# A change to a kernel

A Trainium2 kernel in raw Bass. Each change is traced through the code before it is run; then its result is given, and at the end why.

## The inputs

From the reference program:

~~~python
D_MODEL = 1024
BATCH = 1
SEQ = 256
DEPTH = 2
DEC_BATCH = 8
DEC_SEQ = 4
PAST_LEN = 256
PAGE_SIZE = 128
HEAD_DIM = 64
H_A = 8
H_B = 8
MIX_W_EVEN = (H_A + H_B) * HEAD_DIM
DIL_PATTERNS = ((128, 1), (512, 4), (2048, 16))
WINDOW_MAX = 2048
DIL_Q_BLOCK = 64
SB_Q_BLOCK = 128
SB_BIAS_INIT = -6.0
H_C = 4
DK_C = 128
DV_C = 128
H_D = 16
P_D = 64
N_D = 64
G_D = 4
D_INNER_D = H_D * P_D
CONV_W = 4
CONV_DIM = D_INNER_D + 2 * G_D * N_D
MIX_W_ODD = H_C * DV_C + D_INNER_D
IN_W_ODD = 2 * H_C * DK_C + 2 * H_C * DV_C + D_INNER_D + CONV_DIM + H_D
CHUNK = 64
D_FF = 2816
N_EXPERTS = 8
TOP_K = 2
D_FF_E = 3584
N_EVEN = (DEPTH + 1) // 2
N_ODD = DEPTH // 2
EPS = 1e-6
kernel_name = 'hybrid_dilated_stickbreak_hgrn2_mamba2_step'
~~~

The reference program's inputs, by name, type and shape:

~~~text
x_prompt: float32 [1, 256, 1024]
x_sample: float32 [8, 4, 1024]
cache_win_k: float32 [8, 1, 256, 8, 64]
cache_win_v: float32 [8, 1, 256, 8, 64]
cache_sb_k: float32 [20, 1, 128, 8, 64]
cache_sb_v: float32 [20, 1, 128, 8, 64]
page_table: int32 [8, 2]
state_hgrn: float32 [8, 1, 4, 128, 128]
state_ssm: float32 [8, 1, 16, 64, 64]
state_conv: float32 [8, 1, 3, 1536]
norm_mix_even: float32 [1, 1024]
w_in_even: float32 [1, 1024, 3072]
w_out_even: float32 [1, 1024, 1024]
sb_bias: float32 [1, 8]
norm_ffn_even: float32 [1, 1024]
w1_ffn: float32 [1, 1024, 2816]
w3_ffn: float32 [1, 1024, 2816]
w2_ffn: float32 [1, 2816, 1024]
norm_mix_odd: float32 [1, 1024]
w_in_odd: float32 [1, 1024, 4624]
hgrn_lb_logits: float32 [2, 512]
hgrn_gain: float32 [1, 512]
conv_w: float32 [1, 4, 1536]
conv_b: float32 [1, 1536]
dt_bias: float32 [1, 16]
a_log: float32 [1, 16]
d_skip: float32 [1, 16]
ssm_gain: float32 [1, 1024]
w_out_odd: float32 [1, 1536, 1024]
norm_ffn_odd: float32 [1, 1024]
w_router: float32 [1, 1024, 8]
we1: float32 [1, 8, 1024, 3584]
we3: float32 [1, 8, 1024, 3584]
we2: float32 [1, 8, 3584, 1024]
norm_final: float32 [1024]
~~~

## The kernel

This version passes the check below. Parts that the changes do not touch are left out, as marked.

~~~python
from contextlib import ExitStack
import concourse.bass as bass
import numpy as np
from concourse import mybir
F32 = mybir.dt.float32
F32R = mybir.dt.float32r
I32 = mybir.dt.int32
ALU = mybir.AluOpType
ACT = mybir.ActivationFunctionType
AX = mybir.AxisListType.X
P = 128
D = 1024
DC = D // P
# ... lines 14 to 16 left out
T = TP + TS
# ... lines 18 to 27 left out
NE = 8
# ... lines 29 to 48 left out
VEC = {"norm_mix_even": 0, "norm_ffn_even": 8, "norm_mix_odd": 16, "norm_ffn_odd": 24, "norm_final": 32,
       "hgrn_lb_logits": 40, "hgrn_gain": 48, "ssm_gain": 52, "conv_w": 60, "conv_b": 108}
NVEC = 120
CC = 12
WARM = 5
def shape_constants():
    p = np.arange(P)
    c = {}
    c["ident"] = np.eye(P)
# ... lines 58 to 92 left out
    core = {k: np.asarray(v, np.float32) for k, v in c.items()}
# ... lines 94 to 127 left out
    at, out = 0, {}
# ... lines 129 to 135 left out
    def up(self, by=1):
        self.total += by
        return self.sem, by
    def at(self, n):
        assert self.base + n > 0
        return self.sem, self.base + n
    def all(self):
        return self.sem, self.total
class Kernel:
    def __init__(self, nc, ctx, ins, outs, core, attn):
# ... lines 146 to 150 left out
        self.ps = ctx.enter_context(nc.psum_tensor("ps", [P, 8, 512], F32))
        self.residual = self.sb(ctx, "residual", [P, DC, T])
        self.act = self.sb(ctx, "act", [P, DC, T])
        self.core = self.sb(ctx, "core", [P, self.core_n])
        self.vec = self.sb(ctx, "vec", [P, NVEC])
        self.ones_wide = self.sb(ctx, "ones_wide", [P, T])
# ... lines 157 to 171 left out
    def count(self, name):
        if name not in self.counts:
            self.counts[name] = Count(self.ctx.enter_context(self.nc.semaphore(name)))
        return self.counts[name]
# ... lines 176 to 179 left out
    def warm(self, pe, bank, times):
        for _ in range(times):
            pe.matmul(self.ps[:, bank, 0:T], self.const("ident"), self.ones_wide[:, :], start=True, stop=True)
# ... lines 183 to 188 left out
    def weight_blocks(self):
        i = self.ins
        cols = lambda w, a, n: (w[0].rearrange("(k p) n -> p k n", p=P)[:, :, a:a + n], "cols", n)
        rows = lambda w, a, n: (w[0].rearrange("(k p) n -> p k n", p=P)[:, a:a + n, :], "rows", n)
# ... lines 193 to 196 left out
        blocks += [rows(i["w2_ffn"], 4 * n, min(4, FC - 4 * n)) for n in range(-(-FC // 4))]
        blocks += [cols(i["w_in_odd"], WCOLS * n, min(WCOLS, 4624 - WCOLS * n)) for n in IN_ODD_BLOCKS]
        blocks += [rows(i["w_out_odd"], 4 * n, 4) for n in range(3)]
        return blocks
    def slot(self, n, how, width):
# ... lines 202 to 204 left out
        if how == "rows":
# ... lines 206 to 224 left out
class Squares:
    def __init__(self, k):
        self.k, self.squared = k, k.count("squared")
    def square(self, act, c):
        act.activation(self.k.act[:, c, :], self.k.residual[:, c, :], ACT.Square).then_inc(*self.squared.up())
# ... lines 230 to 235 left out
class Norm:
    def __init__(self, k, s, gain, parts=None):
        self.k, self.gain, self.parts = k, gain, parts
        self.rstd = k.sb(s, f"rstd_{gain}", [P, T])
        self.mean, self.root = k.count("mean"), k.count("root")
        self.normed, self.rounded, self.rest = k.count("normed"), k.count("x_rounded"), k.count("x_rest")
    def roots(self, act, split=None):
# ... lines 243 to 249 left out
        if self.parts:
            for c in range(DC):
# ... lines 252 to 254 left out
                act.copy(self.parts[0][:, c, :], self.k.act[:, c, :]).then_inc(*self.rounded.up())
    def apply(self, dve):
        k, parts = self.k, self.parts
        def take_rest(c):
            dve.wait_ge(*self.rounded.at(c + 1))
            dve.tensor_tensor(parts[1][:, c, :], k.act[:, c, :], parts[0][:, c, :].bitcast(F32), ALU.subtract).then_inc(*self.rest.up())
        dve.tensor_scalar(self.rstd[:, :], k.ps[:, 0, 0:T], 1.0 / D, EPS, ALU.mult, ALU.add).then_inc(*self.mean.up())
        dve.wait_ge(*self.root.at(2))
        for c in range(DC):
            g = VEC[self.gain] + c
            dve.scalar_tensor_tensor(k.act[:, c, :], k.residual[:, c, :], k.vec[:, g:g + 1], self.rstd[:, :],
                                     ALU.mult, ALU.mult).then_inc(*self.normed.up())
            if parts and c >= 1:
                take_rest(c - 1)
        if parts:
            take_rest(DC - 1)
    def await_chunk(self, pe, c):
        pe.wait_ge(*(self.rest if self.parts else self.normed).at(c + 1))
class LateNorm:
    def __init__(self, k, gain, parts, rstd):
        self.k, self.parts, self.rstd, self.first = k, parts, rstd, VEC[gain]
        self.rounded, self.rest = k.count("x_rounded"), k.count("x_rest")
        self.squared, self.folded, self.summed = k.count("squared"), k.count("sq"), k.count("sum")
# ... lines 278 to 288 stand in the diff
    def square(self, act):
        for n in range(2):
            at = slice(4 * n, 4 * n + 4)
            act.activation(self.k.act[:, at, :], self.k.residual[:, at, :], ACT.Square).then_inc(*self.squared.up())
    def fold(self, dve):
        sq = self.k.act
        dve.wait_ge(*self.squared.at(2))
        for n in (4, 2, 1):
            dve.tensor_tensor(sq[:, 0:n, :], sq[:, 0:n, :], sq[:, n:2 * n, :], ALU.add).then_inc(*self.folded.up())
            if n > 1:
                dve.wait_ge(*self.folded.at(3 - n // 2))
# ... lines 300 to 325 left out
class SplitInput:
    def __init__(self, k, x, chunks, parts):
        self.x, self.parts, self.chunks, self.made = x, [Joined(p) for p in parts], chunks, 0
        self.rounded, self.rest = k.count("x_rounded"), k.count("x_rest")
    def round_pair(self, act, n):
        act.copy(self.parts[0][:, 2 * n:2 * n + 2, :], self.x[:, 2 * n:2 * n + 2, :]).then_inc(*self.rounded.up())
    def take_pair(self, dve, n):
        at = slice(2 * n, 2 * n + 2)
        dve.wait_ge(*self.rounded.at(n + 1 - self.made))
        dve.tensor_tensor(self.parts[1][:, at, :], self.x[:, at, :], self.parts[0][:, at, :].bitcast(F32), ALU.subtract)\
           .then_inc(*self.rest.up())
    def await_chunk(self, pe, c):
        if c // 2 >= self.made:
            pe.wait_ge(*self.rest.at(c // 2 + 1 - self.made))
class GroupNorm:
# ... lines 341 to 347 left out
    def scale(self, dve, j):
        dve.wait_ge(*self.rooted.at(2))
        y = self.x[:, j, :]
        dve.scalar_tensor_tensor(y, y, self.k.vec[:, 52 + j:53 + j], self.rs[:, j // 2, :], ALU.mult, ALU.mult).then_inc(*self.scaled.up())
class Split:
# ... lines 353 to 367 left out
    def round_pieces(self, act, c):
        for h in range(2):
# ... lines 370 to 373 left out
            act.copy(self.view(self.hi, h)[:, at, :], raw[:, at, :]).then_inc(*self.hi_done.up())
    def start_products(self, pe, norm, x, tiles, done):
        self.k.warm(pe, 7, 6)
# ... lines 377 to 394 left out
    def round_hi(self, act, h):
# ... lines 396 to 402 left out
        act.copy(self.view(self.hi, h), raw).then_inc(*self.hi_done.up())
# ... lines 404 to 409 left out
    def products(self, pe, out, h, cols, rows, x, first, last, source=None):
        hi, lo = self.view(self.hi, h), self.view(self.lo, h)
        for c, r in enumerate(rows):
# ... lines 413 to 417 left out
        for c, r in enumerate(rows):
            mm = pe.matmul(out, lo[:, c, cols], x[0][:, r, :], start=False, stop=last and c == len(rows) - 1)
        return mm
def gemm(k, tag, first, widths, x, copy_out, by_vector=False, upto=None, load_more=None, gain=None):
# ... lines 422 to 425 left out
    with ExitStack() as s:
        sp_ = Split(k, s, tag, halves, lambda h: done.at(2 * h + 2), pieces=gain is not None)
        norm = Norm(k, s, gain, x) if gain else None
        source = None if norm else x
        x = x if norm else x.parts
        squares = Squares(k)
        with k.stage() as block:
# ... lines 433 to 439 left out
            def _(pe):
                if source:
                    k.warm(pe, 7, 6)
# ... lines 443 to 486 left out
class RouterHead:
    def __init__(self, k, work, early_up):
        self.k, self.early_up = k, early_up
        flat = k.act[:, :, :].rearrange("p c t -> p (c t)")
        self.rows = [flat[:, 0:D], flat[:, D:2 * D]]
# ... lines 492 to 497 left out
        self.gain, self.gains_in = k.const("head_pair"), k.count("x_in")
        at = k.core_at["ssd_past"][0]
        self.last_gain = k.core[:, at:at + D]
        self.gain_of_quarter = k.core[:, at + D:at + D + 256]
        self.wr_in, self.weighted, self.scored, self.turned, self.added, self.step = (k.count(n) for n in (
            "late_in", "normed", "scored", "turned", "residual_added", "dve_step"))
    def turned_at(self, i, u):
        return self.k.ps[0:TILES[i][1], 1 + 3 * u + i, :]
    def load(self, sp):
        k = self.k
        sp.dma_start(self.wr, k.ins["w_router"][0].rearrange("(c p) e -> p c e", p=P)).then_inc(*self.wr_in.up(16))
        sp.dma_start(self.gain, k.ins["norm_ffn_odd"][0].unsqueeze(0).broadcast_to([P, D])).then_inc(*self.gains_in.up(16))
# ... lines 510 to 517 left out
    def weigh(self, dve):
        gain = self.k.vec[:, VEC["norm_ffn_odd"]:VEC["norm_ffn_odd"] + DC].unsqueeze(2).broadcast_to([P, DC, NE])
# ... lines 520 to 522 left out
        dve.tensor_tensor(self.wr, self.wr, gain, ALU.mult).then_inc(*self.weighted.up())
    def score(self, pe, c):
# ... lines 525 to 528 left out
        for i, (a, n) in enumerate(TILES):
            mm = pe.matmul(k.ps[0:n, 0, NE * i:NE * i + NE], k.residual[:, c, a:a + n], self.wr[:, c, :],
# ... lines 531 to 533 left out
    def turn(self, pe, c):
        k = self.k
        pe.wait_ge(*self.added.at(max(c, 3 if c < 4 else 6) + 1))
        for i, (a, n) in enumerate(TILES):
            mm = pe.transpose(self.turned_at(i, c // 4)[:, P * (c % 4):P * (c % 4) + P], k.residual[:, c, a:a + n], k.const("ident"))
        if c % 4 == 3:
            mm.then_inc(*self.turned.up())
    def follow(self, pe, m):
# ... lines 542 to 553 left out
        elif m == 7:
# ... lines 555 to 559 left out
            self.k.warm(pe, 7, 4)
# ... lines 561 to 563 left out
    def take(self, act):
        act.wait_ge(*self.step.at(1))
        act.wait_ge(*self.turned.at(1))
        act.copy(self.rows[0][:, 0:512], self.turned_at(0, 0))
        act.copy(self.rows[1][:, 0:512], self.turned_at(1, 0))
        squared = self.k.count("squared")
        for u in range(2):
            act.wait_ge(*self.turned.at(u + 1))
            for i in range(3 - u):
                if u or i:
                    act.wait_ge(*squared.at(3 * u + i))
                self.square(act, i, u).then_inc(*squared.up())
# ... lines 576 to 588 left out
        earlier = k.const("earlier_expert").rearrange("p (e f) -> p e f", e=NE).unsqueeze(1).broadcast_to([P, 3, NE, NE])
# ... lines 590 to 594 left out
def gemm_rows(k, tag, first, total, x, source=None, norm=None, head=None):
    half_done, added = k.count("row_half_done"), k.count("residual_added")
    nblocks = -(-total // 4)
    halves = [(first + n, j == 0, k.slot(first + n, "rows", min(4, total - 4 * n))[:, 2 * j:2 * j + 2, :], (2, D))
              for n in range(nblocks) for j in range(min(4, total - 4 * n) // 2)]
    last = len(halves) - 1
    with ExitStack() as s:
        sp_ = Split(k, s, tag, halves, lambda h: half_done.at(h + 1))
        if source:
            for part, late in zip(source.parts, parts_of(k, s, tag, total - 2 * source.made)):
                part.bufs.append(late)
            x = source.parts
        squares = Squares(k)
        with k.stage() as block:
# ... lines 609 to 615 left out
            def _(pe):
                k.warm(pe, 7, 3 if norm else 6)
# ... lines 618 to 629 left out
            def _(act):
# ... lines 631 to 641 left out
                if head:
                    head.take(act)
# ... lines 644 to 648 left out
            def _(dve):
# ... lines 650 to 658 left out
                for m in range(DC):
                    dve.wait_ge(*half_done.at(last + m + 1))
                    dve.tensor_tensor(k.residual[:, m, :], k.residual[:, m, :], k.ps[:, m, 0:T],
# ... lines 662 to 664 left out
def copy(eng, out, in_):
    return eng.copy(out, in_) if eng.engine == mybir.EngineType.Activation else eng.tensor_copy(out, in_)
def stage_load_qkv(k, qkv, keys, bias, bias8, pages):
    nc, ins = k.nc, k.ins
    START = k.core_at["ones"][1]
    assert k.core_at["ident"] == (0, P) and START == 2 * P
    halves = [(n, j == 0, k.slot(n, "cols", WCOLS)[:, :, 256 * j:256 * j + 256], (DC, 256)) for n in range(6) for j in range(2)]
    chunks, PIECES, SUM = 2 * len(halves), 4, 7
    with ExitStack() as s:
        tok = k.sb(s, "tok", [P, 3, D])
        rows = k.sb(s, "rows", [P, P])
# ... lines 676 to 682 stand in the diff
        with k.stage() as block:
            sp_.start()
            @block.sync
            def _(sp):
                prompt = ins["x_prompt"][0].rearrange("(t p) d -> p t d", p=P)
                first = ins["w_in_even"][0].rearrange("(k p) n -> p k n", p=P)
                sp.dma_start(k.core[:, 0:START], ins["core_tables"][:, 0:START]).then_inc(*const_in.up(16))
                sp.dma_start(tok[:, 0:2, 0:512], prompt[:, :, 0:512]).then_inc(*x_in.up(16))
                sp.dma_start(tok[0:TS, 2, :], ins["x_sample"].rearrange("b t d -> (b t) d")).then_inc(*x_in.up(16))
                sp.dma_start(tok[:, 0:2, 512:D], prompt[:, :, 512:D]).then_inc(*x_late.up(16))
                sp.dma_start(halves[0][2], first[:, :, 0:256]).then_inc(*k.count("block_loaded0").up(16))
                sp.dma_start(halves[1][2], first[:, :, 256:512]).then_inc(*second_in.up(16))
                k.landed[0], k.issued = k.count("block_loaded0").all(), 1
                k.stream(sp, 3)
                sp.dma_start(k.core[:, START:], ins["core_tables"][:, START:]).then_inc(*k.count("tables_in").up(16))
                sp.dma_start(k.attn[:, :], ins["attn_tables"]).then_inc(*k.count("tables_in").up(16))
                sp.dma_start(pages[:, :], ins["page_table"].rearrange("b j -> (b j)").unsqueeze(0)).then_inc(*k.count("pages_in").up(16))
                sp.dma_start(bias8[:, :], ins["sb_bias"].rearrange("a h -> h a")).then_inc(*k.count("bias_in").up(16))
                sp.dma_start(bias[:, :], ins["sb_bias"].broadcast_to([P, 8])).then_inc(*k.count("bias_in").up(16))
                k.stream(sp, 8)
                sp.wait_ge(*k.freed[5])
                load_window(k, sp, "cache_win_k", keys, 0, [k.count(f"keys_in{b}") for b in range(4)])
# ... lines 705 to 728 stand in the diff
                    pe.wait_ge(*sp_.hi_done.at(c * PIECES // DC + 1))
                    for to, hi, _ in tiles:
                        pe.matmul(to, hi(c), parts[0][:, c, :], start=c == 0, stop=False)
                        pe.matmul(to, hi(c), parts[1][:, c, :], start=False, stop=False)
                pe.wait_ge(*sp_.lo_done.at(1))
                for to, _, lo in tiles:
                    for c in range(DC):
                        mm = pe.matmul(to, lo(c), parts[0][:, c, :], start=False, stop=c == DC - 1)
                    mm.then_inc(*done.up())
                for m in range(2, chunks):
# ... lines 739 to 774 stand in the diff
                    sp_.round_hi(act, h + 2)
            @block.vector
# ... lines 777 to 792 stand in the diff
                norm.await_roots(dve)
                for h in range(len(halves)):
                    if h:
                        sp_.take_lo(dve, h + 1)
                    for m in range(2 * h, 2 * h + 2):
                        dve.wait_ge(*done.at(m + 1))
                        dve.tensor_tensor(qkv[:, m, :], k.ps[:, m % 8, 0:T], rstd[:, :], ALU.mult).then_inc(*out.up())
def load_window(k, sp, name, dst, u, landed):
    for b in range(4):
        sp.dma_start(dst[:, b, :, :], k.ins[name][4 * u + b, 0].rearrange("(j p) h d -> p j (h d)", p=P)).then_inc(*landed[b].up(16))
def store_tokens(k, sp, src, outs, stored):
# ... lines 804 to 809 left out
def stage_attention(k, qkv, v_tokens, k_tokens, keys, bias, bias8, pages):
# ... lines 811 to 814 left out
    with ExitStack() as s:
# ... lines 816 to 833 left out
        scored, taken, z_ready, exped, shifted, weighed, turned, copied, mixed, out = (k.count(n) for n in (
            "scored", "scores_taken", "z_ready", "exped", "shifted", "weighed", "turned", "copied", "mixed", "mixed_out"))
        copied_late, scaled, summed = k.count("copied_odd"), k.count("scaled"), k.count("summed")
# ... lines 837 to 846 left out
        with k.stage() as block:
# ... lines 848 to 887 left out
            def _(pe):
                ident = k.const("ident")
                def tokens(j):
# ... lines 891 to 894 left out
                    for c in range(4):
                        chunk = (8, 16)[src] + c0 + c
                        mm = pe.transpose(k.ps[0:n, 2 + j % 5, P * c:P * c + P], qkv[:, chunk, a:a + n], ident)
# ... lines 898 to 910 left out
                def turn(i):
# ... lines 912 to 915 left out
                    if i >= 1:
                        pe.wait_ge(*copied.at(i))
                    if i >= 3:
                        pe.wait_ge(*copied_late.at(sum(steps[n][1] for n in range(i))))
                    if i >= 1:
                        k.warm(pe, 2, {4: 4, 5: 4, 6: 2, 7: 2}.get(i, 0))
                        pe.wait_ge(*weighed.at(i + 1))
                    for kt in range(steps[i][1] + 1):
                        for j in range(4):
                            mm = pe.transpose(k.ps[:, 2 + kt, P * j:P * j + P], prob[:, i % 2, j, P * kt:P * kt + P], ident)
                    mm.then_inc(*turned.up())
                def mix(i):
                    m, t, g = steps[i]
                    pe.wait_ge(*copied.at(i + 1))
                    if t:
                        pe.wait_ge(*copied_late.at(sum(steps[n][1] for n in range(i + 1))))
# ... lines 932 to 939 left out
                def turn_keys(u, b):
# ... lines 941 to 943 left out
                    for half in range(2):
# ... lines 945 to 948 left out
                        for j in range(2):
                            for c in range(2):
                                mm = pe.transpose(k.ps[:, 5 + half, PAST * c + P * j:PAST * c + P * j + P],
                                                  keys[:, b, j, P * (2 * half + c):P * (2 * half + c) + P], ident)
# ... lines 953 to 966 left out
                def turn_s(u):
                    k.warm(pe, 2, (1, 0, 3, 2)[u])
                    pe.wait_ge(*weighed_s.at(u + 1))
                    for j, (a, n) in enumerate(TILES):
                        mm = pe.transpose(k.ps[0:n, 7, P * j:P * j + P], probs[:, a:a + n], ident)
                    mm.then_inc(*turned_s.up())
                def mix_s(u):
                    k.warm(pe, 2, (3, 0, 0, 0)[u])
# ... lines 975 to 1018 left out
                k.warm(pe, 2, 3)
                collect_s(UNITS - 1)
                k.warm(pe, 2, 3)
            @block.vector
            def _(dve):
# ... lines 1024 to 1026 left out
                def parts(i):
# ... lines 1028 to 1030 left out
                def logits(i):
                    if i >= N_STEPS:
                        return
                    m, t, g, W, x0, zz, _ = parts(i)
# ... lines 1035 to 1047 left out
                def start_weights(i):
                    if i >= N_STEPS:
                        return
                    m, t, g, W, x0, zz, pp = parts(i)
# ... lines 1052 to 1058 left out
                def end_weights(i):
                    if i >= N_STEPS or steps[i][0] == 0:
                        return
                    m, t, g, W, x0, zz, pp = parts(i)
                    ss = soft[i % 2][:, :, 0:W]
                    dve.wait_ge(*summed.at(i - first_new_key + 1))
                    dve.wait_ge(*turned.at(i - 1))
                    for j in range(4):
                        ins = dve.tensor_tensor_scan(prob[:, i % 2, j, 0:W][:, ::-1], k.ones_wide[:, 0:W], ss[:, j, :][:, ::-1],
# ... lines 1068 to 1070 left out
                def take_turned(i):
                    if steps[i][1]:
                        dve.wait_ge(*turned.at(i + 1))
                        dve.wait_ge(*mixed.at(i))
                        dve.tensor_copy(probT[:, 1, :, :], k.ps[:, 3, :].rearrange("p (h n) -> p h n", h=4)).then_inc(*copied_late.up())
# ... lines 1076 to 1101 left out
                def weights_s(u):
# ... lines 1103 to 1108 left out
                    then(dve.tensor_tensor_scan(probs[:, ::-1], k.ones_wide[:, :], softs[:, ::-1], 0.0, ALU.mult, ALU.add))
# ... lines 1110 to 1169 left out
            def _(act):
# ... lines 1171 to 1173 left out
                def take_keys(u, b):
# ... lines 1175 to 1181 left out
                    act.copy(keysT[b][:, 0:2, :], k.ps[:, 5, :].rearrange("p (c n) -> p c n", c=2)).then_inc(*keys_copied[0].up())
# ... lines 1183 to 1197 left out
                def exps(i):
# ... lines 1199 to 1203 left out
                    if m == 0:
                        if i >= 2:
                            act.wait_ge(*turned.at(i - 1))
# ... lines 1207 to 1222 left out
                def take_turned(i):
                    act.wait_ge(*turned.at(i + 1))
                    if i >= 1:
                        act.wait_ge(*mixed.at(i))
                    act.copy(probT[:, 0, :, :], k.ps[:, 2, :].rearrange("p (h n) -> p h n", h=4)).then_inc(*copied.up())
                def take_out(i):
# ... lines 1229 to 1231 left out
                    act.copy(k.act[:, at:at + 2, P * t:P * t + P], k.ps[:, 4, 0:2 * P].rearrange("p (c n) -> p c n", c=2)).then_inc(*out.up())
# ... lines 1233 to 1246 left out
                def take_tokens(j):
# ... lines 1248 to 1250 left out
                    act.copy((k_tokens, v_tokens)[src][0:n, i, P * c0:P * c0 + 4 * P], k.ps[0:n, 2 + j % 5, :]).then_inc(*kv_copied[0].up())
# ... lines 1252 to 1280 left out
def stage_out_even(k, x):
    def copy_out(eng, m):
        return eng.tensor_tensor(k.residual[:, m, :], k.residual[:, m, :], k.ps[:, m, 0:T], ALU.add)
    gemm(k, "_out_even", 6, [WCOLS] * 2, x, copy_out, by_vector=True)
def stage_ffn_up(k, x, hidden_hi, hidden_lo):
    first = 8
    pair_done, gated, made, rounded, rest = (k.count(n) for n in ("pair_done", "gated", "hidden_made", "rounded", "rest"))
# ... lines 1288 to 1290 left out
    with ExitStack() as s:
# ... lines 1292 to 1294 left out
        norm = Norm(k, s, "norm_ffn_even", x)
        with k.stage() as block:
# ... lines 1297 to 1322 left out
            def _(act):
                norm.roots(act, sp_)
                for m in range(FC):
# ... lines 1326 to 1331 left out
                    act.copy(hidden_hi[:, m, :], full[m % 2][:, :]).then_inc(*rounded.up())
            @block.vector
            def _(dve):
                def take_rest(m):
                    dve.wait_ge(*rounded.at(m + 1))
                    dve.tensor_tensor(hidden_lo[:, m, :], full[m % 2][:, :], hidden_hi[:, m, :].bitcast(F32), ALU.subtract)\
                       .then_inc(*rest.up())
                norm.apply(dve)
                sp_.take_lo(dve, 0)
                for m in range(FC):
# ... lines 1342 to 1344 left out
                    if m >= 2:
                        dve.wait_ge(*rest.at(m - 1))
# ... lines 1347 to 1350 left out
Q, F_, V, G, Z, X, DT = 0, 4, 8, 12, 16, 24, 36
# ... lines 1352 to 1354 left out
def stage_in_odd(k, x, proj, conv_in, conv_in_s, dt, xc, hg, dta, par):
# ... lines 1356 to 1366 left out
    first_tap, tapped, silued = (k.count(n) for n in ("first_ready", "taps", "gated"))
# ... lines 1368 to 1372 left out
    f, keep = proj[:, F_:F_ + 4, :], hg["k"]
    w = lambda j, c: k.vec[:, 60 + CC * j + c:61 + CC * j + c]
    bias = lambda c: k.vec[:, 108 + c:109 + c]
    outp = lambda c: xc[:, c, 0:TP]
    outs = lambda c: xc[:, c, TP:T].rearrange("p (b t) -> p b t", t=NT)
    with ExitStack() as s:
        old = k.sb(s, "old_conv", [NB * 3, CC * P])
        lb = k.sb(s, "lb", [P, 20])
        u = dta["rows"][0:HM, :, :, :].rearrange("p s h t -> p (s h t)")[:, 0:T]
        sp_ = Split(k, s, "_in_odd", halves, lambda h: done.at(half_ends[h]), pieces=True)
        norm = Norm(k, s, "norm_mix_odd", x)
        with k.stage() as block:
# ... lines 1385 to 1404 left out
            def _(pe):
                sp_.start_products(pe, norm, x, [[sp_.tile(k.ps[:, 2 * h + j, 0:T], h, j) for j in range(2)] for h in range(2)], [[done] * 2] * 2)
                pe.wait_ge(*past_in.at(16))
                for c in range(CC):
                    mm = pe.transpose(k.ps[:, 7, 24 * c:24 * c + 24], old[:, P * c:P * c + P], k.const("ident")[0:24, 0:24])
# ... lines 1410 to 1426 left out
            def leave(eng, p):
# ... lines 1428 to 1430 left out
                if m < X:
                    return copy(eng, proj[:, m, :], bank[:, 0:T])
                if m < DT:
                    copy(eng, conv_in_s[:, m - X, :, 3:3 + NT], bank[:, TP:T].rearrange("p (b t) -> p b t", t=NT)).then_inc(*placed.up())
                    return copy(eng, conv_in[:, m - X, 3:3 + TP], bank[:, 0:TP])
                return copy(eng, dt[:, :], bank[0:HM, 0:T])
            @block.scalar
            def _(act):
# ... lines 1439 to 1447 left out
                def extra(g):
# ... lines 1449 to 1466 left out
                    if g == 9:
                        await_chunks(act, range(F_, F_ + 4))
                        act.activation(keep, f, ACT.Sigmoid, scale=-1.0).then_inc(*sigmoids.up())
# ... lines 1470 to 1492 left out
            def _(dve):
# ... lines 1494 to 1507 left out
                low, rest = lb[:, 0:4], lb[:, 16:20]
                wide = lambda v: v.unsqueeze(2).broadcast_to([P, 4, T])
                def extra(g):
                    if g == 2:
                        l0, l1 = k.vec[:, 40:44], k.vec[:, 44:48]
# ... lines 1513 to 1515 left out
                    if g == 5:
# ... lines 1517 to 1520 left out
                        then(dve.tensor_tensor(rest, lb[:, 4:8], lb[:, 12:16], ALU.mult))
# ... lines 1522 to 1538 left out
                    if g == 11:
                        dve.wait_ge(*sigmoids.at(2))
                        then(dve.tensor_tensor(f, f, wide(rest), ALU.mult))
                        dve.tensor_tensor(f, f, wide(low), ALU.add).then_inc(*forget.up())
                        dve.tensor_tensor(keep, keep, wide(rest), ALU.mult).then_inc(*dve_step.up())
# ... lines 1544 to 1569 left out
def stage_hgrn(k, proj, hg, mixed_out, dt, dta, par):
# ... lines 1571 to 1574 left out
    dtt, at_s, last = dta["tok"], dta["tok_s"], dta["last"]
# ... lines 1576 to 1579 left out
    with ExitStack() as s:
# ... lines 1581 to 1612 left out
        with k.stage() as block:
# ... lines 1614 to 1639 left out
            def _(dve):
# ... lines 1641 to 1679 left out
                then(dve.tensor_tensor(att[:, :, :], tiles_of(5)[:, 0:9, :],
                                       k.const("ident").unsqueeze(1).broadcast_to([P, 9, P]), ALU.mult), n_["level_in"])
# ... lines 1682 to 1719 left out
            def _(act):
# ... lines 1721 to 1737 left out
                def scale_state(i):
                    hf, c = i // 4, i % 4
                    for b in range(4 * hf, 4 * hf + 4):
                        last = NT * b + NT - 1
                        ins = act.mul(state[:, b, c, :], state[:, b, c, :], eg[:, c, last:last + 1])
# ... lines 1743 to 1745 left out
                for n, dst in enumerate((vt[:, 0, :], vt[:, 1, :], vs[:, :])):
                    act.wait_ge(*n_["tokens_turned"].at(n + 1))
                    act.copy(dst, k.ps[:, n, 0:dst.shape[1]]).then_inc(*n_["tokens_copied"].up())
# ... lines 1749 to 1757 left out
                for b in range(NB):
                    ins = act.mul(vbd[:, b, :], vs[:, :], k.const("batch_of")[:, b:b + 1])
                ins.then_inc(*n_["by_sample"].up())
                level_exp(3)
                for c in range(4):
                    act.mul(gate[:, c, :], gate[:, c, :], k.vec[:, 48 + c:49 + c]).then_inc(*n_["gated"].up())
                act.wait_ge(*n_["inter_dot"].at(1))
                act.copy(from_state[:, :], k.ps[:, 6, 0:P]).then_inc(*n_["inter_taken"].up())
                level_exp(4)
                act.wait_ge(*n_["kd_turned"].at(1))
                act.copy(kdt[:, 0, :], k.ps[:, 7, :]).then_inc(*n_["kd_copied"].up())
                act.wait_ge(*n_["kd_turned"].at(2))
                act.copy(kdt[:, 1, :], k.ps[:, 6, :]).then_inc(*n_["kd_copied"].up())
# ... lines 1771 to 1774 left out
                act.copy(kds[:, :], k.ps[:, 7, 0:P]).then_inc(*n_["kd_copied"].up())
                scale_state(1)
                act.wait_ge(*n_["state_dot"].at(1))
                act.copy(statep[:, :, :], k.ps[:, 6, :].rearrange("p (c v) -> p c v", c=4)).then_inc(*n_["statep"].up())
# ... lines 1779 to 1785 left out
                act.copy(attx[:, :, :], k.ps[:, 3, :].rearrange("p (c n) -> p c n", c=4)).then_inc(*attx_in.up())
# ... lines 1787 to 1794 left out
                for n in range(3):
                    act.wait_ge(*last_turned.at(n + 1))
                    act.copy(last_rows[:, 512 * n:512 * n + 512], k.ps[0:27, 3 + n, :]).then_inc(*last_copied.up())
                act.wait_ge(*dt_turned.at(1))
                act.copy(dtt[:, :, :], k.ps[:, 7, 0:96].rearrange("p (i n) -> p i n", i=2)).then_inc(*dt_copied.up())
                for w in range(4):
                    r = slice(TS * w, TS * w + TS)
                    act.copy(at_s[r, :, :, :], k.ps[r, 7, 96:144].rearrange("p (m J q u) -> p q m J u", m=3, J=2, q=4)[:, w]).then_inc(*dt_copied.up())
                act.copy(dta["skip"][:, :], k.ps[:, 7, 144:152]).then_inc(*dt_copied.up())
            @block.tensor
            def _(pe):
                ident = k.const("ident")
# ... lines 1807 to 1812 left out
                def turn_samples(bank, x):
                    for c in range(4):
                        mm = pe.matmul(k.ps[TS * c:TS * c + TS, bank, 0:P], x[:, c, TP:T], ident, start=True, stop=True, skip_group_check=True)
# ... lines 1816 to 1837 left out
                for i in range(2):
                    for c in range(4):
                        mm = pe.transpose(k.ps[:, i, P * c:P * c + P], tile(v, c, i), ident)
# ... lines 1841 to 1857 left out
                for c in range(4):
                    mm = pe.transpose(k.ps[:, 7, P * c:P * c + P], tile(kd, c, 0), ident)
# ... lines 1860 to 1862 left out
                for c in range(4):
                    mm = pe.transpose(k.ps[:, 6, P * c:P * c + P], tile(kd, c, 1), ident)
# ... lines 1865 to 1896 left out
                pe.matmul(k.ps[:, 2, 0:P], from_state[:, :], ident, start=False, stop=True).then_inc(*n_["y_dot"].up())
# ... lines 1898 to 1904 left out
                for n in range(3):
                    for c in range(4):
                        mm = pe.transpose(k.ps[0:27, 3 + n, P * c:P * c + P], last[:, 4 * n + c, :], ident)
# ... lines 1908 to 1919 left out
def load_rows(k, sp, dta, n):
    landed = k.count(f"keys_in{n % 2}")
    rows = dta["rows_dram"].ap()[4 * n:4 * n + 4, :].unsqueeze(0).broadcast_to([P, 4, TP])
    sp.dma_start(dta["rows"][:, n % 2, :, :], rows).then_inc(*landed.up(16))
    dta["rows_in"].append(landed.all())
def stage_ssd(k, proj, xc, dta, mixed_out, source):
    dtt, at_s, rows, rows_s, ebc = (dta[x] for x in ("tok", "tok_s", "rows", "rows_s", "ebc"))
    first_out = 4
    dve_step = k.count("dve_step")
    with ExitStack() as s:
# ... lines 1930 to 1958 left out
        def parts(x):
# ... lines 1960 to 1967 left out
        with k.stage() as block:
# ... lines 1969 to 1981 left out
            def _(pe):
                ident = k.const("ident")
# ... lines 1984 to 2096 left out
            def _(dve):
# ... lines 2098 to 2107 left out
                def take(j):
                    y = mixed_out[:, first_out + j, 0:TP]
                    dve.wait_ge(*n_["y_dot"].at(j + 1))
                    then(dve.scalar_tensor_tensor(y, xc[:, j, 0:TP], dta["skip"][:, j:j + 1], k.ps[:, 5 + j % 2, 0:TP], ALU.mult, ALU.add), n_["y_taken"])
                    dve.tensor_tensor(y, y, proj[:, Z + j, 0:TP], ALU.mult).then_inc(*n_["scaled"].up())
# ... lines 2113 to 2202 left out
            def _(act):
# ... lines 2204 to 2217 left out
                def take_states(b):
                    act.wait_ge(*n_["st_turned"].at(b + 1))
                    act.copy(stT[:, b, :, :], k.ps[:, b % 4, :].rearrange("p (q n) -> p q n", q=4)).then_inc(*n_["st_copied"].up())
# ... lines 2221 to 2225 left out
                for n in range(2):
                    r = half(n)
                    act.copy(bs[r, :, :], k.ps[r, 1, 0:256].rearrange("p (J z) -> p J z", J=2)[:, :, half(n)]).then_inc(*b_taken.up())
                decay(1)
                act.wait_ge(*n_["tokens_turned"].at(7))
                act.copy(bt[:, :, :], k.ps[:, 2, :].rearrange("p (i n) -> p i n", i=2)).then_inc(*b_taken.up())
# ... lines 2232 to 2247 left out
                act.copy(y_tok[:, :, :], k.ps[:, 4, 0:TP].rearrange("p (w n) -> p w n", w=2)).then_inc(*n_["inter_taken"].up())
# ... lines 2249 to 2256 left out
                act.copy(statep[:, :, :], k.ps[:, 7, :].rearrange("p (j n) -> p j n", j=8)).then_inc(*n_["statep"].up())
# ... lines 2258 to 2275 left out
    at = r % DOWN_SLOTS
# ... lines 2277 to 2283 left out
def stage_experts(k, moe, head):
# ... lines 2285 to 2287 left out
    I = ITEMS
    raw, table, pick = (moe[x] for x in ("raw", "table", "pick"))
    lg, chosen, sums = head.lg, head.chosen, head.sums
    with ExitStack() as s:
# ... lines 2292 to 2297 left out
        tok = k.sb(s, "xn_tokens", [P, 3, D])
        rows = [head.rows[0], head.rows[1], tail[:, :]]
# ... lines 2300 to 2336 left out
        summed, copied, averaged, inverted, exp_in, exped, ranked, counted, slotted, found = (k.count(x) for x in (
# ... lines 2338 to 2348 left out
        with k.stage() as block:
            xn_in = stored.at(48)
            @block.sync
            def _(sp):
# ... lines 2353 to 2402 left out
                for i, (a, n) in enumerate(TILES):
                    sp.wait_ge(*done.at(i + 1))
                    dst = k.outs[0][0, a:a + n, :] if i < 2 else k.outs[1].rearrange("b t d -> (b t) d")
                    sp.dma_start(dst, rows[i]).then_inc(*stored.up(16))
# ... lines 2407 to 2432 left out
            def _(pe):
# ... lines 2434 to 2498 left out
                for g in range(3):
                    for i, (_, n) in enumerate(TILES):
                        if g == 0 and i != 1:
                            pe.wait_ge(*copied.at(3 + i // 2))
# ... lines 2503 to 2518 left out
            def _(dve):
# ... lines 2520 to 2581 left out
                for i, (_, n) in enumerate(TILES):
                    for q in range(4):
                        quarter = lambda a: a.rearrange("p (c q r) -> p q c r", c=DC, q=4)[:, q, :, :]
                        dve.scalar_tensor_tensor(tok[0:n, i, 256 * q:256 * q + 256].rearrange("p (c r) -> p c r", c=DC), quarter(rows[i][0:n, :]),
                                                 rstd[0:n, i:i + 1], quarter(head.gain[0:n, :]), ALU.mult, ALU.mult).then_inc(*xn_made.up())
# ... lines 2587 to 2600 left out
                ident = k.const("ident").unsqueeze(1).broadcast_to([P, 3, P])
                dve.tensor_tensor(at_slot[:, 0, :, :], ident, home[:, 1, :].unsqueeze(2).broadcast_to([P, 3, P]), ALU.mult).then_inc(*diagonal.up())
                dve.tensor_tensor(at_slot[:, 1, :, :], ident, moe["gate"][:, 1, :].unsqueeze(2).broadcast_to([P, 3, P]), ALU.mult).then_inc(*diagonal.up())
# ... lines 2604 to 2665 left out
            def _(act):
                head.square(act, 2, 1).then_inc(*summed.up())
                act.copy(tail[:, 0:512], head.turned_at(2, 0)).then_inc(*copied.up())
# ... lines 2669 to 2672 left out
                for i in range(3):
                    act.copy(rows[i][:, 512:D], head.turned_at(i, 1)).then_inc(*copied.up())
                act.wait_ge(*exp_in.at(1))
                act.activation(gate[:, :, :], gate[:, :, :], ACT.Exp).then_inc(*exped.up())
                for i, (a, n) in enumerate(TILES):
                    act.wait_ge(*xn_made.at(4 * i + 4))
                    act.dma_start(moe["xn_dram"].ap()[a:a + n, :], tok[0:n, i, :]).then_inc(*stored.up(16))
# ... lines 2680 to 2688 left out
                def copy_y(i):
                    act.wait_ge(down_used, i * DOWN + (DOWN + DOWN_SLOTS))
                    act.copy(y[:, 0:2, :], k.ps[:, 6, :].rearrange("p (g d) -> p g d", g=2)).then_inc(y_copied, 1)
                    act.copy(y[:, 2, :], k.ps[:, 7, 0:256]).then_inc(item_taken, 1)
# ... lines 2693 to 2700 left out
                def square(j):
                    n = TILES[j][1]
                    act.wait_ge(*added.at(6 + j + 1))
                    act.activation(first[j], rows[j], ACT.Square, accum_out=stat[0:n, j, 0:1]).then_inc(*squared.up())
# ... lines 2705 to 2716 left out
def program(nc, ins, outs, core, attn):
    with ExitStack() as ctx:
        k = Kernel(nc, ctx, ins, outs, core, attn)
        with ExitStack() as early:
# ... lines 2721 to 2732 left out
            with ExitStack() as s:
                hidden = [k.sb(s, f"hidden{n}", [P, FC, T], F32R) for n in ("_hi", "_lo")]
                with ExitStack() as g:
                    parts = parts_of(k, g, "_up", DC)
                    stage_ffn_up(k, parts, *hidden)
                gemm_rows(k, "_down", 19, FC, hidden)
            with ExitStack() as s:
# ... lines 2740 to 2746 left out
                dta = {"acum": acum, "wend": wend, "tok": k.sb(s, "dt_tokens", [P, 2, 48]),
                       "skip": k.sb(s, "skip", [P, 8]), "sq": k.act, "tok_s": k.sb(s, "dt_samples", [P, 3, 2, 2]), "rows_in": [],
                       "rows_dram": nc.dram_tensor("decay_rows", [HM, TP], F32), "rows_s_dram": nc.dram_tensor("decay_rows_s", [HM, TS], F32)}
                dta["last"] = proj[:, F_:F_ + 2, :].rearrange("p c t -> p (c t)")[:, 0:27 * CC].rearrange("p (c n) -> p c n", c=CC)
                dta["rows"] = k.sb(s, "decay_rows_all", [P, 2, 4, TP])
                dta["rows_s"] = k.sb(s, "decay_rows_samples", [P, 2, 2, TS])
                dta["ebc"] = k.sb(s, "ebc", [P, 8, TS])
                with ExitStack() as c:
                    conv_in = k.sb(c, "conv_in", [P, CC, TP + 3])
                    conv_in_s = k.sb(c, "conv_in_s", [P, CC, NB, NT + 3])
                    with ExitStack() as g:
                        parts = parts_of(k, g, "_in_odd", DC)
# ... lines 2759 to 2761 left out
                with ExitStack() as c:
                    parts = parts_of(k, c, "_hgrn_out", 4)
# ... lines 2764 to 2788 left out
    core, attn = shape_constants()
# ... lines 2790 to 2802 left out
~~~

## The check

Each version is built for the chip and then run in the instruction-level simulator with its race detector on. The run must end, and the outputs must be finite and agree with the reference within bounds. A version can fail by a data race, a semaphore race, a deadlock, NaN or inf, wrong values, a read of memory that it has not written, or a refusal by the build. The simulator fills memory that was never written with NaN and refuses most reads of bytes that still belong to an earlier tile.

## Change 1, to the kernel above

~~~diff
--- before.py
+++ after.py
@@ -278,11 +278,11 @@
         self.mean, self.root = k.count("mean"), k.count("root")
     def gain(self, c):
         return self.k.vec[:, self.first + c:self.first + c + 1]
-    def round_chunk(self, act, c):
-        act.mul(self.parts[0][:, c, :], self.k.residual[:, c, :], self.gain(c)).then_inc(*self.rounded.up())
-    def take_chunk(self, dve, c):
+    def round_chunk(self, act, c, x):
+        act.mul(self.parts[0][:, c, :], x, self.gain(c)).then_inc(*self.rounded.up())
+    def take_chunk(self, dve, c, x):
         dve.wait_ge(*self.rounded.at(c + 1))
-        dve.scalar_tensor_tensor(self.parts[1][:, c, :], self.k.residual[:, c, :], self.gain(c), self.parts[0][:, c, :].bitcast(F32),
+        dve.scalar_tensor_tensor(self.parts[1][:, c, :], x, self.gain(c), self.parts[0][:, c, :].bitcast(F32),
                                  ALU.mult, ALU.subtract).then_inc(*self.rest.up())
     def await_chunk(self, pe, c):
         pe.wait_ge(*self.rest.at(c + 1))
@@ -676,7 +676,8 @@
         parts = parts_of(k, s, "_qkv", DC)
         rstd = k.sb(s, "rstd_qkv", [P, T])
         const_in, vec_in, x_in, x_late, second_in = (k.count(n) for n in ("const_in", "vec_in", "x_in", "rows_in", "late_in"))
-        turned, copied, copied_late, vec_ready = k.count("turned"), k.count("copied"), k.count("copied_odd"), k.count("first_ready")
+        turned, copied, vec_ready = k.count("turned"), k.count("copied"), k.count("first_ready")
+        bank_of = lambda c: 2 + c % 6
         done, out = k.count("product_done"), k.count("odd_out")
         sp_ = Split(k, s, "_qkv", halves, lambda h: done.at(2 * h + 2), lead=PIECES - 1)
         norm = LateNorm(k, "norm_mix_even", parts, rstd)
@@ -705,24 +706,27 @@
             @block.tensor
             def _(pe):
                 def turn(c):
-                    if c >= 4:
-                        pe.wait_ge(*copied.at(c - 3))
+                    if c >= 6:
+                        pe.wait_ge(*copied.at(c - 5))
+                        pe.wait_ge(*norm.rest.at(c - 5))
                     for i, (a, n) in enumerate(TILES):
-                        mm = pe.transpose(k.ps[:, 4 + c % 4, a:a + n], tok[0:n, i, P * c:P * c + P], ident[0:n, 0:n])
+                        mm = pe.transpose(k.ps[:, bank_of(c), a:a + n], tok[0:n, i, P * c:P * c + P], ident[0:n, 0:n])
                     mm.then_inc(*turned.up())
                 pe.wait_ge(*k.count("zeroed").at(1))
                 for _ in range(WARM):
-                    pe.matmul(k.ps[:, 3, 0:T], k.ones_wide[:, 0:P], k.ones_wide[:, :], start=True, stop=True)
+                    pe.matmul(k.ps[:, 1, 0:T], k.ones_wide[:, 0:P], k.ones_wide[:, :], start=True, stop=True)
                 pe.wait_ge(*const_in.at(16))
                 ident = k.const("ident")
                 pe.wait_ge(*vec_in.at(16))
-                pe.transpose(k.ps[:, 2, 0:NVEC], rows[0:NVEC, :], ident[0:NVEC, 0:NVEC]).then_inc(*vec_ready.up())
+                pe.transpose(k.ps[:, 0, 0:NVEC], rows[0:NVEC, :], ident[0:NVEC, 0:NVEC]).then_inc(*vec_ready.up())
                 pe.wait_ge(*x_in.at(32))
                 for c in range(4):
                     turn(c)
                 pe.wait_ge(*x_late.at(16))
                 for c in range(4, DC):
                     turn(c)
+                k.warm(pe, 1, 6)
+                pe.wait_ge(*vec_ready.at(2))
                 tiles = [sp_.tile(k.ps[:, j, 0:T], 0, j) for j in range(2)]
                 for c in range(DC):
                     norm.await_chunk(pe, c)
@@ -739,36 +743,32 @@
                     h = m // 2
                     if m % 2 == 0:
                         pe.wait_ge(*sp_.hi_at(h))
+                    if m == 2:
+                        pe.wait_ge(*copied.at(DC))
                     if m == SUM:
                         pe.wait_ge(*norm.mean.at(1))
                     if m >= 8:
                         pe.wait_ge(*out.at(m - 7))
                     sp_.products(pe, k.ps[:, m % 8, 0:T], h, slice(P * (m % 2), P * (m % 2) + P), range(DC), parts, True, True).then_inc(*done.up())
-                    if m == 2:
+                    if m == 3:
                         norm.sum(pe, SUM)
             @block.scalar
             def _(act):
                 def piece(p):
                     n = DC // PIECES
                     act.copy(sp_.view(sp_.hi, 0)[:, n * p:n * p + n, :], halves[0][2][:, n * p:n * p + n, :]).then_inc(*sp_.hi_done.up())
-                def take(c):
-                    act.wait_ge(*turned.at(c + 1))
-                    act.copy(k.residual[:, c, :], k.ps[:, 4 + c % 4, 0:T]).then_inc(*copied_late.up())
-                    act.wait_ge(*copied_late.at(c - 3))
                 act.dma_start(rows[0:NVEC, :], ins["vectors"]).then_inc(*vec_in.up(16))
                 act.preload_act_table_set(LOG_EXP)
                 act.wait_ge(*vec_ready.at(2))
-                for c in range(4):
-                    act.wait_ge(*copied.at(c + 1))
-                    norm.round_chunk(act, c)
-                for c in range(4, DC):
-                    take(c)
-                    norm.round_chunk(act, c)
+                for c in range(DC):
+                    act.wait_ge(*turned.at(c + 1))
+                    norm.round_chunk(act, c, k.ps[:, bank_of(c), 0:T])
                 act.wait_ge(*k.arrived(0))
                 for p in range(PIECES):
                     piece(p)
                 act.wait_ge(*second_in.at(16))
                 sp_.round_hi(act, 1)
+                act.wait_ge(*copied.at(DC))
                 norm.square(act)
                 norm.roots(act)
                 for h in range(len(halves)):
@@ -777,16 +777,18 @@
             def _(dve):
                 dve.memset(k.ones_wide[:, :], 1.0).then_inc(*k.count("zeroed").up())
                 dve.wait_ge(*vec_ready.at(1))
-                dve.tensor_copy(k.vec[:, :], k.ps[:, 2, 0:NVEC]).then_inc(*vec_ready.up())
+                dve.tensor_copy(k.vec[:, :], k.ps[:, 0, 0:NVEC]).then_inc(*vec_ready.up())
                 dve.wait_ge(*vec_ready.at(2))
-                for c in range(4):
+                def keep(c):
                     dve.wait_ge(*turned.at(c + 1))
-                    dve.tensor_copy(k.residual[:, c, :], k.ps[:, 4 + c, 0:T]).then_inc(*copied.up())
-                    if c:
-                        norm.take_chunk(dve, c - 1)
-                for c in range(3, DC):
-                    norm.take_chunk(dve, c)
+                    dve.tensor_copy(k.residual[:, c, :], k.ps[:, bank_of(c), 0:T]).then_inc(*copied.up())
+                for c in range(DC):
+                    if c < 2:
+                        keep(c)
+                    norm.take_chunk(dve, c, k.ps[:, bank_of(c), 0:T])
                 sp_.take_lo(dve, 0)
+                for c in range(2, DC):
+                    keep(c)
                 norm.fold(dve)
                 sp_.take_lo(dve, 1)
                 norm.take_mean(dve, SUM)
~~~

### Trace

1. Diff, in order.
 - `LateNorm.round_chunk` and `take_chunk` get an argument `x` in place of `k.residual[:, c, :]`; they touch `parts[0]`, `parts[1]`, `rounded`, `rest`.
 - `stage_load_qkv` drops `copied_late` ("copied_odd") and adds `bank_of = 2 + c % 6`.
 - PE: `turn` uses banks 2..7. From c = 6 it waits on `copied.at(c - 5)` and `rest.at(c - 5)`. The start-up matmuls move from bank 3 to 1 and the vector transpose from bank 2 to 0. `k.warm(pe, 1, 6)` and a wait `vec_ready.at(2)` are new.
 - PE products: a wait `copied.at(DC)` at m = 2; `norm.sum` moves from after m = 2 to after m = 3.
 - ACT: `take` is gone; all eight chunks are rounded straight from PSUM; a wait `copied.at(DC)` precedes `square`.
 - DVE: vectors are read from bank 0; `keep(0)` and `keep(1)` run early, `keep(2..7)` after `take_lo(dve, 0)`; `take_chunk` reads PSUM.

2. Signatures and operands. `round_chunk(act, c, x)` is an ACT multiply of a PSUM [128, 288] fp32 view by a [P,1] SBUF scale into `parts[0]`. `take_chunk` has one PSUM tensor (`x`), one SBUF tensor (`parts[0]`) and a pointer scalar. The Trainium skill's PSUM page says a VectorE instruction may take at most one tensor input from PSUM; there is one here. Outputs go to SBUF, so the 4-byte PSUM write rule is not involved. In the printed code `LateNorm(` is built only in this stage, so no visible caller keeps the old arity.

3. Bank map. c = 0..5 goes to banks 2..7, c = 6 to bank 2, c = 7 to bank 3. Does `turn(6)` overwrite bank 2 while it is still read? Its readers for c = 0 are `keep(0)` (copied 1), `round_chunk(0)` (rounded 1) and `take_chunk(0)` (rest 1). `turn(6)` waits on copied 1 and rest 1. `take_chunk(0)` itself waits on `rounded.at(1)`, so rest 1 implies that ACT's read has ended. `turn(7)` waits on copied 2 and rest 2 for bank 3. All three readers are covered in both cases.

4. Can those waits form a cycle? DVE order: keep(0), take(0), keep(1), take(1), take(2) ... take(7), take_lo(0), keep(2) ... keep(7). Copied 2 and rest 2 need turned 2 and rounded 2, from turns 0 and 1, which wait only on loads and on `zeroed`, from DVE's first instruction. Then turned 7 and 8 follow, ACT rounds 6 and 7, and DVE reaches take(6) and take(7). keep(2) would be copied 3, but no turn needs more than copied 2. No cycle.

5. Late keeps: is the data still in the bank? keep(2..5) read banks 4..7, which no later turn rewrites. keep(6) and keep(7) read banks 2 and 3 holding chunks 6 and 7, after turned 7 and 8. The next PE write into bank 2 is product m = 2, behind `copied.at(8)`. Products m = 3..7 and the sum in bank 7 follow on PE after that wait. ACT and `take_chunk` reads have ended as well, since PE passed `rest.at(8)` through `await_chunk(pe, 7)`. Closed.

6. Banks 0 and 1. PE writes 120 columns of bank 0 and DVE reads them under `vec_ready.at(1)`. The first product goes to bank 0 behind `vec_ready.at(2)`, which needs both the PE and the DVE increment. Bank 1 receives start-up matmuls, six warm matmuls and the second product, all on PE with no reader between. `warm` reads `ident` (const_in 16) and `ones_wide` (zeroed 1), both already waited on. The product tiles open each bank with `start=c == 0`.

7. `copied.at(8)` at m = 2: does DVE need something later from PE to give it? keep(2..7) sit behind `take_lo(dve, 0)`, which takes the remainder of the first weight half. Its printed producer is `piece(p)` on ACT, which follows the eight rounds and `arrived(0)`. PE's earlier `lo_done.at(1)` uses the same `take_lo`. `take_lo`'s body is left out, but its place after the eight `take_chunk` calls is unchanged.

8. Moved sum. PE: product 2, product 3, sum into bank 7, product 4. DVE: fold, take_lo(1), take_mean. ACT: round_hi(1), `copied.at(8)`, square, roots, then round_hi(2). Product 3 belongs to half 1 and needs hi(1) and lo(1), both made before `take_mean` and before `roots`. The sum needs the fold, which needs squared 2, which needs copied 8. Product 4 needs half 2, produced after `roots`; the sum precedes it, so `roots` can proceed. m = 7 waits on `mean.at(1)` before bank 7 is reused. No cycle.

9. Residual. All eight chunks are written by DVE `keep`. ACT's `square` reads chunks 0..3 and 4..7 behind `copied.at(8)`. No earlier instruction in this stage reads residual now: `round_chunk` and `take_chunk` read PSUM. `fold` writes `k.act` behind squared 2. Every chunk is written once, with right indices.

10. Semaphores. `copied` is incremented only by DVE, `rounded` only by ACT, `rest` only by DVE, `turned` only by PE. `copied` now ends at base + 8 rather than base + 4; `at` counts from `base`, whose update is left out. "copied_odd" is no longer raised here, and the waits on it that used `c - 3` are gone with `take`. Attention asks for the name again and counts from its own base.

11. Two readers in one bank. DVE's `keep(0)` and ACT's `round_chunk(0)` are both released by `turned.at(1)` and read bank 2, partitions 0..127. Nothing orders the two reads; chunk 1 in bank 3 can meet the same way. From chunk 2 on, `take_chunk(c)` waits for `rounded.at(c + 1)` and the keeps come after all takes, so those are ordered. The Trainium skill's PSUM page says that on silicon read against read by ScalarE and VectorE in one bank and quadrant also raises a collision. Is that a failure of this check? As memory accesses two reads change nothing and either order gives the same bytes. Whether the simulator's detector counts two reads as a bank conflict is not settled by the printed lines. This stays open as a real hardware hazard and the main risk.

12. Numbers. Rounding from PSUM gives the same fp32 values that residual held, since the copy is fp32 to fp32. `parts[0] + parts[1]` is still gain times x, and `rstd` is applied at the end as before.

13. Weighing. No deadlock, stale bank, unwritten read or shared-semaphore ambiguity was found. The riskiest rewritten access, `turn(6)` over bank 2, is closed by `pe.wait_ge(*norm.rest.at(c - 5))` with the `copied` wait. The only remaining candidate is the unordered pair of reads of banks 2 and 3, which would fall under B if the detector treats reads as colliding. The forecast is a pass, with that reservation.

Verdict before the run: it passes the check (chance of passing: 66 in 100).

### Result

The version failed with a data race.

~~~text
PsumBankConflict: PSUM bank conflict (core 0): Activation READ(ps) and the earlier DVE READ(ps) both use PSUM bank 2, partitions 0-31, and nothing orders them: the earlier instruction is DVE instruction #3 and engine Activation is only synchronized with DVE instructions through #2.
Prior Instruction I-841 : DVE TensorCopy wait:S[turned]>=1 out=[dt.float32@residual_set:[[2304, 128], [1, 288]]] in=[dt.float32@ps_set+1024:[[4096, 128], [1, 288]]]  update:S[copied]++1
Current Instruction I-780 : ACT Activation wait:S[turned]>=1 out=[dt.float32r@x_hi_qkv_set:[[2304, 128], [1, 288]]] in=[dt.float32@ps_set+1024:[[4096, 128], [1, 288]], 0, dt.float32@vec_set:[[120, 128], [1, 1]], 0] func=ActivationFunctionType.Identity  update:S[x_rounded]++1
~~~

## Trying a fix

Step 11 found this pair. I-841, `keep(0)`, and I-780, `round_chunk(0)`, each wait only for `turned` 1 and read bank 2; chunk 1 repeats it in bank 3. `keep` must also wait for `rounded.at(c + 1)`, as `take_chunk` does.

~~~diff
--- before.py
+++ after.py
@@ -781,4 +781,5 @@
                 dve.wait_ge(*vec_ready.at(2))
                 def keep(c):
+                    dve.wait_ge(*norm.rounded.at(c + 1))
                     dve.wait_ge(*turned.at(c + 1))
                     dve.tensor_copy(k.residual[:, c, :], k.ps[:, bank_of(c), 0:T]).then_inc(*copied.up())
~~~

Every DVE read of a chunk's bank now follows ACT's read of it, so banks 2 and 3 are covered for chunks 0 and 1 and the later keeps are already ordered. ACT's rounds 0 and 1 need only `turned` and `vec_ready` 2, which DVE gives before `keep(0)`, so no cycle forms. Counts, space and values do not change. The remaining risk is a fault in the moved sum or the late keeps that this message hid. Chance of passing: 88 in 100.

The patched version passed the check.

The run confirms that the wait on `norm.rounded` before each `keep` clears the conflict and that no second fault stood behind it; the patched version was not run on a chip. It cures the fault by a real order. `keep(0)` and `keep(1)` give up overlap with ACT's reads of their banks. The direct PSUM reads, late keeps and moved sum stay. The older `turned` wait in `keep` is now implied by the `rounded` wait.

## Why change 1 failed

The rule that decides the case is in the Trainium skill's PSUM page: two engines on one bank and quadrant at once collide, reads against reads included. On a chip the page reports `PSUM_COLLISION`, status 1004, and mostly wrong data in colliding reads.

Before the change ACT rounded chunks 0 to 3 from `k.residual` after `copied.at(c + 1)`, so only DVE read those from PSUM; only ACT read chunks 4 to 7 there, after PE's `copied` waits.

The trace in hindsight. Step 11 found the exact pair and bank, and cited the rule, then set it aside: "As memory accesses two reads change nothing and either order gives the same bytes." It left open whether the detector counts reads, although the PSUM page counts reads against reads and says that colliding readers mostly get wrong data. The two `turned.at(c + 1)` waits, one in `keep` and one in the ACT loop, with no `rounded` wait before `keep(0)`, settled it before the run. Step 13 then ranked this certain lack of order below a pass.

Step 3 is right for what it tests, the PE overwrite of banks 2 and 3, but it lists the readers of bank 2 without asking what orders them against each other. Step 11's statement that keeps from chunk 2 on are ordered holds: DVE passes `rounded.at(8)` in `take_chunk(7)` before `keep(2)`. Steps 4, 7 and 8, on cycles and the moved sum, are borne out by the pass of the patched version.

To carry over. When a change lets both ScalarE and VectorE read the same PSUM bank in the same quadrant, check that a semaphore orders the two reads against each other, as well as each against the PE write; the PSUM page counts two reads of one bank and quadrant as a collision.
